# A change to a kernel

A Trainium2 kernel in raw Bass. Each change is traced through the code before it is run; then its result is given, and at the end why.

## The inputs

From the reference program:

~~~python
D_MODEL = 1024
BATCH = 1
SEQ = 256
DEPTH = 1
SSM_EXPAND = 2
D_INNER = SSM_EXPAND * D_MODEL
SSM_HEAD_DIM = 64
SSM_HEADS = D_INNER // SSM_HEAD_DIM
SSM_GROUPS = 4
SSM_STATE = 128
SSM_CONV = 4
SSM_CHUNK = 128
D_CONV = D_INNER + 2 * SSM_GROUPS * SSM_STATE
ATT_HEADS = 16
ATT_HEAD_DIM = 64
ATT_KV_GROUPS = 4
ATT_HPG = ATT_HEADS // ATT_KV_GROUPS
ATT_WIDTH = ATT_HEADS * ATT_HEAD_DIM
KV_WIDTH = ATT_KV_GROUPS * ATT_HEAD_DIM
CMP_BLOCK = 32
CMP_STRIDE = 16
CMP_HIDDEN = 256
SLC_BLOCK = 64
SLC_TOPK = 16
WINDOW = 512
ATT_Q_BLOCK = 64
FORCE_BONUS = 1000.0
N_BRANCH = 2
EPS = 1e-6
NEG_INF = -1e30
IN_SIZES = (D_INNER, D_CONV, SSM_HEADS, ATT_WIDTH, 6 * KV_WIDTH, 3 * ATT_HEADS, ATT_WIDTH, N_BRANCH * D_MODEL)
IN_SPLITS = tuple(int(v) for v in np.cumsum(IN_SIZES)[:-1])
IN_TOTAL = int(sum(IN_SIZES))
kernel_name = 'hybrid_ssd_nsa_griffin_block'
_drawn_inputs = setup_inputs
def setup_inputs(seed: int = 0) -> dict:
    key = jax.random.key(seed)
    ks = jax.random.split(key, 24)
    nl = DEPTH
    def nrm(k, shape, sd):
        return jax.random.normal(k, shape, jnp.float32) * sd
    dt0 = jnp.exp(jax.random.uniform(ks[9], (nl, SSM_HEADS), jnp.float32, math.log(1e-3), math.log(1e-1)))
    fan_cmp = CMP_BLOCK * ATT_HEAD_DIM
    return {
        'x': nrm(ks[0], (BATCH, SEQ, D_MODEL), 1.0),
        'c': nrm(ks[1], (BATCH, D_MODEL), 1.0),
        'w_ada': nrm(ks[2], (nl, D_MODEL, 3 * D_MODEL), 0.5 * D_MODEL ** -0.5),
        'b_ada': nrm(ks[3], (nl, 3 * D_MODEL), 0.01),
        'g_pre': 1.0 + nrm(ks[4], (nl, D_MODEL), 0.05),
        'g_post': 1.0 + nrm(ks[5], (nl, D_MODEL), 0.05),
        'w_in': nrm(ks[6], (nl, D_MODEL, IN_TOTAL), D_MODEL ** -0.5),
        'conv_w': nrm(ks[7], (nl, SSM_CONV, D_CONV), SSM_CONV ** -0.5),
        'conv_b': nrm(ks[8], (nl, D_CONV), 0.01),
        'dt_bias': dt0 + jnp.log(-jnp.expm1(-dt0)),
        'a_log': jnp.log(jax.random.uniform(ks[10], (nl, SSM_HEADS), jnp.float32, 1.0, 16.0)),
        'd_skip': 1.0 + nrm(ks[11], (nl, SSM_HEADS), 0.1),
        'g_ssm_norm': 1.0 + nrm(ks[12], (nl, D_INNER), 0.05),
        'w_ssm_out': nrm(ks[13], (nl, D_INNER, D_MODEL), D_INNER ** -0.5),
        'cmp_pos_k': nrm(ks[14], (nl, CMP_BLOCK, ATT_HEAD_DIM), 0.1),
        'cmp_w1_k': nrm(ks[15], (nl, fan_cmp, CMP_HIDDEN), fan_cmp ** -0.5),
        'cmp_w2_k': nrm(ks[16], (nl, CMP_HIDDEN, ATT_HEAD_DIM), CMP_HIDDEN ** -0.5),
        'cmp_pos_v': nrm(ks[17], (nl, CMP_BLOCK, ATT_HEAD_DIM), 0.1),
        'cmp_w1_v': nrm(ks[18], (nl, fan_cmp, CMP_HIDDEN), fan_cmp ** -0.5),
        'cmp_w2_v': nrm(ks[19], (nl, CMP_HIDDEN, ATT_HEAD_DIM), CMP_HIDDEN ** -0.5),
        'w_nsa_out': nrm(ks[20], (nl, ATT_WIDTH, D_MODEL), ATT_WIDTH ** -0.5),
        'w_out': nrm(ks[21], (nl, D_MODEL, D_MODEL), D_MODEL ** -0.5),
    }
def setup_inputs(seed=0):
    import zlib
    import numpy as np
    out = dict(_drawn_inputs(seed))
    spreads = {}
    factors = {'b_ada': 4.38,
     'conv_b': 8.0,
     'd_skip': 2.923,
     'g_ssm_norm': 2.891,
     'cmp_pos_k': 64.0,
     'cmp_pos_v': 6.157,
     'cmp_w1_k': 5.192,
     'cmp_w2_k': 5.071}
    for name, (base, spread) in spreads.items():
        noise = np.random.default_rng([zlib.crc32(name.encode()), seed]).standard_normal(out[name].shape)
        drawn = base * np.exp(spread * noise) if base else spread * noise
        out[name] = jnp.asarray(drawn.astype(out[name].dtype))
    for name, factor in factors.items():
        out[name] = (out[name] * factor).astype(out[name].dtype)
    return out
~~~

## The kernel

This version passes the check below. Parts that the changes do not touch are left out, as marked.

~~~python
import numpy as np
import concourse.bass as bass
from concourse import mybir
P = 128
SEQ, D_MODEL = 256, 1024
D_INNER, SSM_HEADS, HEAD_DIM, SSM_GROUPS, STATE, CHUNK = 2048, 32, 64, 4, 128, 128
ATT_HEADS, KV_GROUPS, HPG = 16, 4, 4
CMP_BLOCK, CMP_STRIDE, CMP_HIDDEN = 32, 16, 256
N_CMP = (SEQ - CMP_BLOCK) // CMP_STRIDE + 1
EPS = 1e-6
NEG = -1e30
KT = D_MODEL // P
NCHUNK = SEQ // CHUNK
HPC = SSM_HEADS // SSM_GROUPS
QUADS = SSM_HEADS // 4
TPG = 4
D_CONV = D_INNER + 2 * SSM_GROUPS * STATE
OFF_Z = 0
OFF_X = D_INNER
OFF_B = OFF_X + D_INNER
OFF_C = OFF_B + SSM_GROUPS * STATE
OFF_DT = OFF_X + D_CONV
OFF_Q = OFF_DT + SSM_HEADS
OFF_KV = OFF_Q + ATT_HEADS * HEAD_DIM
OFF_GATE = OFF_KV + 6 * KV_GROUPS * HEAD_DIM
OFF_ZA = OFF_GATE + 3 * ATT_HEADS
OFF_MG = OFF_ZA + ATT_HEADS * HEAD_DIM
GATE_ROW = 64
PAIRS = ((("dtg", 0), ("b", 0)), (("kc", 0), ("b", 1)), (("kc", 1), ("b", 2)), (("vc", 0), ("b", 3)), (("vc", 1), ("c", 0)))
PAIR_READ = (PAIRS[0], (("b", 1),), (("kc", 0), ("kc", 1), ("b", 2)), (("b", 3),), (("vc", 0), ("vc", 1), ("c", 0)))
HALF_K = KT // 2
GATE_FROM = 7
# ... lines 33 to 53 left out
UNITS = weight_units()
NATIVE = ("w1k", "w1v")
CONV = ("b", "c", "x")
LAST_PART = {"w1k": 3, "w1v": 3, "ssm": 1, "ag": 8, "pair": 1}
def tiles_done(u):
    kind, j, part = UNITS[u]
    if part != LAST_PART.get(kind, 0):
        return ()
    return PAIR_READ[j] if kind == "pair" else ((kind, j),)
LAST_UNIT = {tile: u for u in range(len(UNITS)) for tile in tiles_done(u)}
def schedule():
    after = {}
    def put(u, *steps):
        after.setdefault(u, []).extend(steps)
# ... lines 68 to 82 left out
        last = g == SSM_GROUPS - 1
# ... lines 84 to 109 left out
    def after_tile(n, *steps):
        put(tiles[n], *steps)
# ... lines 112 to 140 left out
STEPS, LATE_STEPS = schedule()
SPLIT_IDX, NATIVE_IDX, TILE_IDX = {}, {}, {}
# ... lines 143 to 150 left out
SPLIT_UNITS = sorted(SPLIT_IDX)
T_STEPS = ("dtT", "acs", "cb", "xt", "ea", "ssq", "hidT", "kcp", "vcp", "vt", "cs", "ct", "pt")
T_IDX, S_IDX, Y_IDX = {}, {}, {}
for _s in STEPS:
    if _s[0] in T_STEPS:
        for _n in range(2 if _s[0] == "pt" else 1):
# ... lines 157 to 169 left out
    elif _kind in ("z", "za", "w1k", "w1v"):
        TH_IDX[(_kind, _j)] = len(TH_IDX)
PAR = {}
def _par(name, n):
    PAR[name] = (PAR["end"][1] if "end" in PAR else 0, (PAR["end"][1] if "end" in PAR else 0) + n)
    PAR["end"] = (0, PAR[name][1])
for _name, _n in (("c", KT), ("conv_w", 96), ("conv_b", 24), ("dt_bias", 1), ("g_pre", 8), ("g_post", 8), ("b_ada", 24),
                  ("g_ssm", 16), ("d_skip", 16), ("a_log", SSM_HEADS), ("pos_k", 32), ("pos_v", 32)):
    _par(_name, _n)
CST = {}
def _cst(name, n):
    CST[name] = (CST["end"][1] if "end" in CST else 0, (CST["end"][1] if "end" in CST else 0) + n)
    CST["end"] = (0, CST[name][1])
for _name, _n in (("ident", P), ("ones", P), ("tri", P), ("tri_strict", P), ("mask_sl", P), ("mask_qk", P),
                  ("onehot", SSM_HEADS)):
    _cst(_name, _n)
G_BANKS = 3
BANKS = ("gemm0", "gemm1", "gemm2", "score0", "score1", "small1", "y_or_o")
HOME = {("dtg", 0): ("gemm0", 0), ("b", 0): ("gemm0", 1), ("b", 1): ("gemm1", 0), ("b", 2): ("gemm2", 0),
        ("b", 3): ("score0", 0), ("c", 0): ("score1", 0), ("kc", 0): ("small1", 0), ("kc", 1): ("small1", 1),
        ("vc", 0): ("y_or_o", 0), ("vc", 1): ("y_or_o", 1)}
SECOND_HALVES = [tile for tile in HOME if HOME[tile][1]]
FIRST_HALVES = [tile for tile in HOME if tile not in SECOND_HALVES and (HOME[tile][0], 1) in HOME.values()]
BEFORE, _n = {}, 0
# ... lines 194 to 200 left out
RAW_SLOTS, HI_SLOTS, LO_SLOTS = 7, 4, 4
H_POOL = (2, 6)
H_DVE = tuple(k for k in range(KT) if k not in H_POOL)
EARLY_SPLITS = range(len(PAIRS), 17)
OUT_K = 2
OUT_N = 512
AHEAD = LO_SLOTS - 1
def lo_share(n):
    return 8 if UNITS[SPLIT_UNITS[n]][0] in ("x", "z") else 6
def lo_rests(n):
    return sum(1 for m in range(n + 1) if lo_share(m) < 8)
def build(nc, xT, x_tok, par_in, cst_in, alibi_q, alibi_k, w_ada1, w2_dram, cbias_dram, wpack, gate_bias, g_post_rows, out):
    f32, f32r, bf16 = mybir.dt.float32, mybir.dt.float32r, mybir.dt.bfloat16
    ALU, ACT, AX = mybir.AluOpType, mybir.ActivationFunctionType, mybir.AxisListType
    cursor = [(nc.sbuf_base + 63) // 64 * 64]
    def place(name, shape, dt, at=None):
        size = (int(np.prod(shape[1:])) * (2 if dt == bf16 else 4) + 63) // 64 * 64
        off = cursor[0] if at is None else at
        if at is None:
            cursor[0] += size
        return nc.alloc_sbuf_tensor_at(name, shape, dt, offset=off)
    MOD = place("mod", [P, 16], f32)
    EPSC = place("eps_columns", [P, 3], f32)
    AB = place("ada_scale", [P, 16], f32)
    cursor[0] += 128
    h_at = cursor[0]
    HH = place("h_hi", [P, KT, SEQ], f32r)
    HL = place("h_lo", [P, KT, SEQ], f32r)
    RAW = place("w_raw", [P, RAW_SLOTS, 1024], f32)
    cursor[0] += 64
    WH = place("w_hi", [P, HI_SLOTS, 1024], f32r)
    WL = place("w_lo", [P, LO_SLOTS, 1024], f32r)
    SM = place("softmax_small", [P, 2, 4, 4], f32)
    cursor[0] += 384
    ag_at = cursor[0]
    AG = place("ada_gate_products", [P, D_MODEL], f32)
    PR = place("params", [P, PAR["end"][1]], f32)
    CS = place("consts", [P, CST["end"][1]], f32)
    IDB = place("ident_bf16", [P, P], bf16)
    MSL = place("mask_sl_bf16", [P, P], bf16)
    MQK = place("mask_qk_bf16", [P, P], bf16)
    CW = place("conv_half", [P, 120], f32)
    GATE = place("att_gate", [P, 2, ATT_HEADS, 3], f32)
    ys_at = cursor[0]
    F0 = place("dt_gate_T", [P, SEQ], f32)
    DTT = place("dt_gate_tok", [P, 2, P], f32)
    DT = place("dt", [P, 2, SSM_HEADS], f32)
    DTW = place("dt_work", [P, 6, 2, SSM_HEADS], f32)
    ADT4 = place("adt4", [P, 2, 4, SSM_HEADS], f32)
    TP = place("acs_rows", [P, 2, P], f32)
    ST = place("acs_cols", [P, 3, P], f32r)
    AEX = place("exp_a_log", [P, SSM_HEADS], f32)
    cursor[0] = ys_at + 8192
    YS = place("y_ssm_out", [P, 8, SEQ], f32, at=ys_at)
    z_at = cursor[0]
    Z = place("z_gate_then_y", [P, 16, SEQ], f32)
    YNH = place("ynorm_hi", [P, 16, SEQ], f32r, at=z_at)
    YNL = place("ynorm_lo", [P, 16, SEQ], f32r)
    ZA = place("z_att_then_o", [P, 8, SEQ], f32)
    q_at = cursor[0]
    QS = place("q_hi_lo", [P, ATT_HEADS, SEQ], f32r)
    KH = place("k_hi", [P, KV_GROUPS, 2, SEQ], f32r)
    KL = place("k_lo", [P, KV_GROUPS, 2, SEQ], f32r)
    V = place("v", [P, 2, 2, KV_GROUPS, HEAD_DIM], f32)
# ... lines 265 to 267 left out
    ADA = place("w_ada_shift_scale", [P, 2, KT, 1024], f32, at=z_at)
    XT = place("x_T", [P, KT, SEQ], f32, at=over_at)
    HF = place("h", [P, KT, SEQ], f32, at=over_at + 8 * kb)
    SQX = place("x_sq", [P, KT, SEQ], f32, at=over_at + 8 * kb)
    RX = place("rstd_x", [P, 2, SEQ], f32, at=over_at + 16 * kb)
    ROWS = place("ada_rows", [P, 512], f32, at=over_at + 18 * kb)
    XG = place("x_conv_T", [P, 2, TPG, SEQ], f32, at=q_at)
    BTT = place("b_T", [P, 4, SEQ], f32, at=q_at + 8 * kb)
    CTT = place("c_T", [P, 4, SEQ], f32, at=q_at + 12 * kb)
    XDT = place("x_dt", [P, 2, HPC, HEAD_DIM], f32, at=q_at + 18 * kb)
    CB = place("cb_T", [P, 3, 4, P], f32, at=q_at + 22 * kb)
    HI4 = place("acs_hi", [P, 3, P], f32r, at=over_at + 24 * kb)
    MV = place("seg_moving", [P, 2, 4, P], f32r, at=over_at)
    EX = place("decay", [P, 2, 4, P], f32, at=over_at + 4 * kb)
    MM = place("cb_decay", [P, 2, 4, P], f32, at=over_at + 8 * kb)
    EA = place("decay_across", [P, 4, P], f32, at=over_at + 12 * kb)
    CE = place("cb_decay_across", [P, 4, P], f32, at=over_at + 14 * kb)
    SQ = place("y_sq", [P, 4, SEQ], f32, at=over_at + 16 * kb)
    YT = place("y_tmp", [P, 2, SEQ], f32, at=ag_at)
    SQS = place("y_sq_sums", [P, SSM_GROUPS, SEQ], f32, at=q_at + 28 * kb)
    RN = [place("rstd_y01", [P, 2, SEQ], f32, at=q_at + 32 * kb), place("rstd_y23", [P, 2, SEQ], f32, at=ag_at + 2 * kb)]
    BLK = place("cmp_blocks", [P, 2, 16, KV_GROUPS * N_CMP], f32, at=over_at + 24 * kb)
    KVC = place("kv_cmp_T", [P, 4, SEQ], f32, at=over_at + 32 * kb)
    HID = place("cmp_hidden", [P, 2, CMP_HIDDEN], f32, at=over_at + 36 * kb)
    HVR = place("hid_v_T", [P, 2, KV_GROUPS, 4, 32], f32, at=over_at + 38 * kb)
    ACC = place("conv_acc", [P, 2, SEQ], f32, at=over_at + 42 * kb)
    TH = place("tanh_tmp", [P, 2, SEQ], f32, at=over_at + 44 * kb)
    HIDK = place("hid_k_T", [P, 2, 60], f32, at=over_at + 46 * kb)
    KC = place("k_cmp_hi_lo", [P, KV_GROUPS, 32], f32r, at=over_at + 46 * kb + 512)
    W2 = place("w_compress_2", [P, 384], f32, at=over_at)
    CBI = place("cmp_bias_and_valid", [P, 544], f32, at=over_at + 28 * kb)
    MT = place("merge_tanh", [P, 16, SEQ], f32, at=over_at)
    CSW = place("cmp_scores", [P, 2, ATT_HEADS, 16], f32, at=ys_at + 4 * kb)
    CSM = place("cmp_small", [P, 3, 2, ATT_HEADS], f32, at=ys_at + 6 * kb)
    E = place("probs", [P, 2, 2, 384], f32, at=over_at + 16 * kb)
    PT = place("probs_T", [P, 2, 2, 384], f32, at=over_at + 22 * kb)
    PC = place("cmp_probs", [P, 2, ATT_HEADS, 32], f32, at=ys_at)
    PCT = place("cmp_probs_T", [P, KV_GROUPS, SEQ], f32, at=over_at + 28 * kb)
    VC = place("v_cmp", [P, KV_GROUPS, 2, P], f32, at=over_at + 32 * kb)
    ALQ = place("alibi_q", [P, ATT_HEADS * SEQ], bf16, at=over_at + 36 * kb)
    ALK = place("alibi_k", [P, 2, SEQ], bf16, at=over_at + 49 * kb)
    Q2 = place("q_hi_and_alibi", [P, 2, SEQ], f32r, at=over_at + 47 * kb)
    VT = place("v_T", [P, 2, SEQ], f32, at=over_at + 44 * kb)
    OH = place("o_hi", [P, 8, SEQ], f32r, at=h_at)
    OL = place("o_lo", [P, 8, SEQ], f32r, at=h_at + 8 * kb)
    MH = place("merged_hi", [P, 8, SEQ], f32r, at=z_at)
    ML = place("merged_lo", [P, 8, SEQ], f32r, at=z_at + 8 * kb)
    MTMP = place("merge_tmp", [P, 2, 2, SEQ], f32, at=over_at + 16 * kb)
    GPR = place("g_post_rows", [P, D_MODEL], f32, at=q_at)
    GR = place("gate_rows", [P, D_MODEL], f32, at=q_at + 4 * kb)
    SQO = place("out_sq", [P, 2, 2, OUT_N], f32, at=q_at + 8 * kb)
    OG = place("out_tok", [P, 2, D_MODEL], f32, at=q_at + 16 * kb)
    SSO = place("out_sq_sums", [P, 2, 2], f32, at=q_at + 24 * kb)
    RO = place("rstd_out", [P, 2, 3], f32, at=q_at + 24 * kb + 64)
    XR = place("x_residual", [P, 2, D_MODEL], f32, at=over_at + 28 * kb)
    def par(name, lo=0, hi=None):
        a, b = PAR[name]
        return PR[:, a + lo:(b if hi is None else a + hi)]
    def cst(name, lo=0, hi=None):
        a, b = CST[name]
        return CS[:, a + lo:(b if hi is None else a + hi)]
    GB = [nc.alloc_psum_tensor(f"gemm{i}", [P, 512], f32) for i in range(G_BANKS)]
    SB = [nc.alloc_psum_tensor(f"score{i}", [P, 512], f32) for i in range(2)]
    TB = [nc.alloc_psum_tensor(f"small{i}", [P, 512], f32) for i in range(2)]
    YB = nc.alloc_psum_tensor("y_or_o", [P, 512], f32)
    sems = {}
    def sem(name):
        if name not in sems:
            sems[name] = nc.alloc_semaphore(name)
        return sems[name]
# ... lines 338 to 345 left out
    t_full, t_free, s_full, s_free = ([sem(f"{n}{b}") for b in range(2)] for n in ("t_full", "t_free", "s_full", "s_free"))
# ... lines 347 to 349 left out
    consts_made, zeros, bank_zeroed = sem("consts_made"), sem("zeros"), sem("bank_zeroed")
# ... lines 351 to 355 left out
    mv_done, ce_done, ypre_done, ysq_done, ysum_done, recip_done, ynf_done, ynh_done, yn_done = map(
        sem, ("mv", "ce", "ypre", "ysq", "ysum", "recip", "ynf", "ynh", "yn"))
    mm_done = [sem("mm0"), sem("mm1")]
    blk_done = [sem("blk0"), sem("blk1")]
    kl_alibi, q2_done, kch_done, kh_done, qh_done, cs_sub, cs_exp, pc_done, max_done, p_done, oh_done, o_split = map(
        sem, ("kl_alibi", "q2", "kch", "kh", "qh", "cs_sub", "cs_exp", "pc", "max", "p", "oh", "o_split"))
    ag_done, ag_in, g_post_in, mf_done, mh_done, ml_done, eps_made = map(
# ... lines 363 to 366 left out
    def conv_index(kind, j):
        return {"b": j, "c": 4 + j, "x": 8 + j}[kind]
    def conv_src(kind, j):
        return {"x": j, "b": 16 + j, "c": 20 + j}[kind]
    def conv_dst(kind, j):
        return {"b": BTT, "c": CTT}[kind][:, j, :] if kind != "x" else XG[:, (j // TPG) % 2, j % TPG, :]
    ada_sums, ada_cols = TB[0][:, 0:256], TB[0][:, 256:512]
    zeroed = ["hid_v", "v_cmp", "k_cmp", "p_cmp", "q2", "k_lo"]
    def shift(k):
        o = KT * (k // HALF_K) + k % HALF_K
        return MOD[:, o:o + 1]
    def wait_zeros(eng, name):
        eng.wait_ge(zeros, zeroed.index(name) + 1)
    def wait_small_full(eng, key):
        eng.wait_ge(t_full[T_IDX[key] % 2], T_IDX[key] // 2 + 1)
    def wait_small_out(eng, key):
        eng.wait_ge(t_free[T_IDX[key] % 2], T_IDX[key] // 2 + 1)
    def wait_tile_full(eng, tile):
        u = LAST_UNIT[tile]
        if u in SPLIT_IDX:
            eng.wait_ge(unit_mm, SPLIT_IDX[u] + 1)
        else:
            eng.wait_ge(native_mm, NATIVE_IDX[u] + 1)
# ... lines 390 to 393 left out
    def home(tile):
        bank, half = HOME[tile]
        return bank_of[bank][:, SEQ * half:SEQ * half + SEQ]
    def freed(tile):
        return g_free[HOME[tile]]
    def wait_tile_out(eng, tile):
        if tile in out_count:
            eng.wait_ge(freed(tile), out_count[tile])
        else:
            eng.wait_ge(gated, TH_IDX[tile] + 1)
    def wait_y_full(eng, key):
        eng.wait_ge(y_full, Y_IDX[key] + 1)
    def wait_y_out(eng, key):
        eng.wait_ge(y_free, Y_IDX[key] + 1)
    def compress_blocks(eng, e, b, g):
# ... lines 409 to 413 left out
        for n in range(2):
            for half in range(2):
                r = PR[rows, pos + 16 * half + n:pos + 16 * half + 16:2].unsqueeze(2).to_broadcast([64, 8, N_CMP])
                e.tensor_tensor(BLK[64 * n:64 * n + 64, b, 8 * half:8 * half + 8, N_CMP * g:N_CMP * (g + 1)],
                                kv[:, n, :, half:half + N_CMP], r, ALU.add).then_inc(blk_done[b], 1)
                if b:
                    eng.wait_ge(blk_done[b], 4 * g + 2 * n + half + 1)
    with nc.Block() as block:
        @block.sync
# ... lines 423 to 474 left out
        def _(pe):
# ... lines 476 to 480 left out
                last = nc.tensor.matmul(YB[:, 0:SEQ], cst("ones"), SQX[:, k, :], start=(k == 0), stop=(k == KT - 1))
            last.then_inc(ssx_full, 1)
            def ada_rows(s):
                for k in range(KT):
                    if k % 2 == 0:
                        pe.wait_ge(ada_in[HALF_K * s + k // 2], 16)
                    for j in range(4):
                        last = nc.tensor.matmul(ada_sums[32 * j:32 * j + 1, :], par("c", k, k + 1),
                                                ADA[:, s, k, 256 * j:256 * j + 256], start=(k == 0), stop=(k == KT - 1))
                last.then_inc(ada_full, 1)
            def ada_columns(s):
                pe.wait_ge(rows_done, s + 1)
                for m in range(2):
                    o = 256 * s + P * m
                    last = nc.tensor.transpose(ada_cols[:, P * m:P * m + P], ROWS[:, o:o + P], ident)
                last.then_inc(modT_full, 1)
# ... lines 497 to 500 left out
            def begin_small(key):
                n = T_IDX[key]
                if n >= 2:
                    pe.wait_ge(t_free[n % 2], n // 2)
                return TB[n % 2]
            def end_small(ins, key):
                ins.then_inc(t_full[T_IDX[key] % 2], 1)
# ... lines 508 to 528 left out
            def weight_unit(u):
# ... lines 530 to 568 left out
                if kind in NATIVE:
                    b = 0 if kind == "w1k" else 1
                    pe.wait_ge(w_in[u % RAW_SLOTS], 16 * (u // RAW_SLOTS + 1))
                    if part == 0:
                        pe.wait_ge(blk_done[b], 16)
                    for r in range(4):
                        rows = slice(64 * (r % 2), 64 * (r % 2) + 60)
# ... lines 576 to 603 left out
            for step in STEPS:
# ... lines 605 to 646 left out
                elif what == "seg":
                    n = S_IDX[step]
                    for c in range(2):
                        if n >= 1:
                            pe.wait_ge(s_free[c], n)
                        if i == 0 and c == 0:
                            pe.wait_ge(cols_ready, 6)
                            pe.wait_ge(consts_made, 5)
                        if i == 0:
                            wait_tile_out(pe, ("c", 0) if c else ("b", 3))
                        pe.wait_ge(mv_done, 4 * (i + 1))
                        mv = MV[:, c, :, :].rearrange("p j l -> p (j l)")
                        nc.tensor.matmul(SB[c][:, :], ST[:, c, :], mv, start=True, stop=False)
                        last = nc.tensor.matmul(SB[c][:, :], IDB[:], MSL[:].unsqueeze(1).to_broadcast([P, 4, P]),
                                                start=False, stop=True)
                        last.then_inc(s_full[c], 1)
                elif what == "ea":
                    key = step + (0,)
# ... lines 665 to 668 left out
                elif what == "y":
# ... lines 670 to 672 left out
                    else:
                        wait_tile_out(pe, ("vc", 0))
                        wait_tile_out(pe, ("vc", 1))
                    pe.wait_ge(mm_done[0], i + 1)
                    pe.wait_ge(mm_done[1], i + 1)
                    pe.wait_ge(ce_done, i + 1)
                    wait_small_out(pe, ("xt", (g, 1), 0))
# ... lines 680 to 694 left out
                    last = nc.tensor.matmul(bank[:, :], cst("ones"), SQS[:, 2 * i:2 * i + 2, :].rearrange("p g l -> p (g l)"),
                                            start=True, stop=True)
# ... lines 697 to 754 left out
                elif what == "sc":
                    n = S_IDX[step]
                    if i == 0:
                        for tile in (("ks", 0), ("ks", 1), ("kw", 0), ("kw", 1)):
                            wait_tile_out(pe, tile)
                        pe.wait_ge(kl_alibi, 1)
                    pe.wait_ge(q2_done, i + 1)
                    for qt in range(2):
                        pe.wait_ge(s_free[qt], n)
                        nk = P * (qt + 1)
                        o = SB[qt][:, 0:2 * nk].rearrange("p (b k) -> p b k", b=2)
# ... lines 766 to 804 left out
                elif what == "agB":
                    pe.wait_ge(y_free, Y_IDX[step])
                    pe.wait_ge(ag_done, KT)
                    nc.tensor.matmul(YB[:, :], cst("ones"), AG[:, OUT_N * i:OUT_N * i + OUT_N],
                                     start=True, stop=True).then_inc(y_full, 1)
            for t in range(2):
                for q in range(4):
# ... lines 812 to 815 left out
        def _(act):
            def split_hi(n):
                u = SPLIT_UNITS[n]
                act.wait_ge(w_in[u % RAW_SLOTS], 16 * (u // RAW_SLOTS + 1))
                if n >= HI_SLOTS:
                    act.wait_ge(unit_mm, n - HI_SLOTS + 1)
                nc.scalar.copy(WH[:, n % HI_SLOTS, :], RAW[:, u % RAW_SLOTS, :]).then_inc(hi_ready, 1)
            def tanh_half(tile, src, rows=P):
                k = TH_IDX[tile]
                if k >= 2:
                    act.wait_ge(gated, k - 1)
                nc.scalar.activation(TH[0:rows, k % 2, :], src, ACT.Tanh, scale=0.5).then_inc(th_full, 1)
            def square_out(half, t):
                nc.scalar.activation(SQO[:, half, t, :], (SB, TB)[half][t][:, :], ACT.Square,
                                     accum_out=SSO[:, half, t:t + 1]).then_inc(osq_done, 1)
            pending = []
            def read_out(tile):
# ... lines 833 to 844 left out
                if kind in CONV:
                    ci, col = conv_index(kind, j), conv_src(kind, j)
                    if ci >= 2:
                        act.wait_ge(gated, max(v for k, v in TH_IDX.items() if k[0] in CONV and conv_index(*k) == ci - 2) + 1)
                    nc.scalar.activation(ACC[:, ci % 2, :], bank, ACT.Identity, bias=CW[:, 96 + col:97 + col],
                                         scale=CW[:, 4 * col + 3:4 * col + 4]).then_inc(conv_acc, 1)
# ... lines 851 to 885 left out
                elif kind == "mg":
                    nc.scalar.activation(MT[:, j, :], bank, ACT.Tanh, scale=0.5).then_inc(freed(tile), 1)
                elif kind == "nsa":
                    act.wait_ge(mf_done, j + 1)
# ... lines 890 to 897 left out
            act.wait_ge(ssx_full, 1)
            nc.scalar.activation(RX[:, 0, :], YB[:, 0:SEQ], ACT.Sqrt, bias=EPSC[:, 0:1], scale=1.0 / D_MODEL).then_inc(rx_done, 1)
            split_hi(0)
            def copy_rows(s):
                act.wait_ge(ada_full, s + 1)
                nc.scalar.copy(ROWS[:, 256 * s:256 * s + 256], ada_sums).then_inc(rows_done, 1)
            def make_h_hi(s):
                act.wait_ge(ab_done, s + 1)
                for k in range(HALF_K * s, HALF_K * (s + 1)):
                    nc.scalar.activation(HH[:, k, :], XT[:, k, :], ACT.Identity, bias=shift(k),
                                         scale=AB[:, k:k + 1]).then_inc(h_hi, 1)
            def moving_rows(quad):
                for j in range(4):
                    head = 4 * quad + j
                    nc.scalar.activation(MV[:, :, j, :], TP[:], ACT.Identity,
                                         scale=cst("onehot", head, head + 1)).then_inc(mv_done, 1)
            copy_rows(0)
            split_hi(1)
# ... lines 916 to 920 left out
            for step in LATE_STEPS:
# ... lines 922 to 942 left out
                elif what == "dtT":
# ... lines 944 to 946 left out
                    nc.scalar.activation(GATE[:], DTT[:, :, GATE_ROW:GATE_ROW + 48].rearrange("p c (h n) -> p c h n", n=3),
                                         ACT.Tanh, scale=0.5).then_inc(gate_tanh, 1)
                elif what == "dtE":
                    nc.scalar.activation(AEX[:], par("a_log"), ACT.Exp).then_inc(a_exp, 1)
                    act.wait_ge(abs_done, 1)
                    nc.scalar.activation(DTW[:, 2], DTW[:, 0], ACT.Exp, scale=-1.0).then_inc(dt_exp, 1)
                elif what == "dtL":
                    act.wait_ge(dt_u, 1)
                    nc.scalar.activation(DTW[:, 4], DTW[:, 3], ACT.Ln).then_inc(dt_ln, 1)
                    act.wait_ge(dt_ln, 1)
                    nc.scalar.activation(DTW[:, 5], DTW[:, 4], ACT.Exp, scale=-1.0).then_inc(dt_inv, 1)
                elif what == "acs":
                    wait_small_full(act, key)
                    nc.scalar.copy(HI4[:], bank[:, 0:3 * P].rearrange("p (c l) -> p c l", c=3)).then_inc(hi4_done, 1)
                elif what == "cb":
                    wait_small_full(act, key)
                    nc.scalar.copy(CB[:, i, :, :].rearrange("p g l -> p (g l)"), bank[:, :]).then_inc(release, 1)
                    if i == 0:
                        act.wait_ge(cols_ready, 6)
                        act.wait_ge(cst2_in_s, 16)
                        moving_rows(0)
                elif what == "seg":
                    n = S_IDX[step]
                    for c in range(2):
                        act.wait_ge(s_full[c], n + 1)
                        if i >= 1:
                            act.wait_ge(mm_done[c], i)
                        nc.scalar.activation(EX[:, c, :, :].rearrange("p j l -> p (j l)"), SB[c][:, :],
                                             ACT.Exp).then_inc(s_free[c], 1)
                elif what == "ea":
                    wait_small_full(act, key)
                    if i >= 1:
                        act.wait_ge(ce_done, i)
                    nc.scalar.activation(EA[:].rearrange("p j l -> p (j l)"), bank[:, :], ACT.Exp).then_inc(release, 1)
                    if i + 1 < QUADS:
                        moving_rows(i + 1)
# ... lines 983 to 987 left out
                elif what == "ssq":
                    wait_small_full(act, key)
                    nc.scalar.activation(RN[i].rearrange("p g l -> p (g l)"), bank[:, :], ACT.Sqrt,
                                         bias=EPSC[:, 1:2], scale=SSM_GROUPS / D_INNER).then_inc(release, 1)
                elif what == "ynhi":
                    act.wait_ge(ynf_done, i + 1)
# ... lines 994 to 1019 left out
                elif what == "cs" and i == 1:
                    act.wait_ge(cs_sub, 1)
                    nc.scalar.activation(CSW[:], CSW[:], ACT.Exp).then_inc(cs_exp, 1)
                elif what == "ct":
                    wait_small_full(act, key)
                    nc.scalar.copy(PCT[:, 2 * i:2 * i + 2, :].rearrange("p g q -> p (g q)"), bank[:, :]).then_inc(release, 1)
                elif what == "ex":
# ... lines 1027 to 1029 left out
                    for qt in range(2):
                        act.wait_ge(max_done, 2 * i + qt + 1)
                        nk = P * (qt + 1)
                        for b in range(2):
                            c = 2 * qt + b
                            last = nc.scalar.activation(E[:, k, b, P * qt:P * qt + nk], SB[qt][:, nk * b:nk * b + nk], ACT.Exp,
                                                        bias=SM[:, k, 0, c:c + 1], accum_out=SM[:, k, 1, c:c + 1])
                        last.then_inc(s_free[qt], 1)
                elif what == "pt":
                    wait_small_full(act, key)
# ... lines 1040 to 1050 left out
            for t in range(2):
# ... lines 1052 to 1055 left out
                nc.scalar.activation(RO[:, t, 1:2], SSO[:, 1, t:t + 1], ACT.Sqrt, bias=RO[:, t, 0:1],
                                     scale=1.0 / D_MODEL).then_inc(std_done, 1)
        @block.vector
        def _(dve):
            count = [0]
            def link(ins):
                count[0] += 1
                ins.then_inc(dve_seq, 1)
                dve.wait_ge(dve_seq, count[0])
            def split_lo(n):
                u = SPLIT_UNITS[n]
                dve.wait_ge(hi_ready, n + 1)
                if n >= LO_SLOTS:
                    dve.wait_ge(unit_mm, n - LO_SLOTS + 1)
                c = P * lo_share(n)
                nc.vector.tensor_tensor(WL[:, n % LO_SLOTS, 0:c], RAW[:, u % RAW_SLOTS, 0:c], WH[:, n % HI_SLOTS, 0:c],
                                        ALU.subtract).then_inc(lo_ready, 1)
            def gate(tile, out_ap, src, rows=P):
                k = TH_IDX[tile]
                dve.wait_ge(th_full, k + 1)
                if tile[0] in CONV:
                    wait_tile_out(dve, tile)
                nc.vector.scalar_tensor_tensor(out_ap, TH[0:rows, k % 2, :], 1.0, src, ALU.add, ALU.mult).then_inc(gated, 1)
            def ada_gate(k):
                u = UNITS.index(("ag", 0, k))
                dve.wait_ge(w_in[u % RAW_SLOTS], 16 * (u // RAW_SLOTS + 1))
                raw = RAW[:, u % RAW_SLOTS, :]
                if k == 0:
                    dve.wait_ge(ag_in, 16)
                else:
                    dve.wait_ge(ag_done, k)
                nc.vector.scalar_tensor_tensor(AG[:], raw, par("c", k, k + 1), AG[:], ALU.mult, ALU.add).then_inc(ag_done, 1)
            def gate_out(half, t):
                if half == 0 and t == 0:
                    wait_y_out(dve, ("agB", 1))
                dve.wait_ge(osq_done, 2 * half + t + 1)
                cols = slice(OUT_N * half, OUT_N * half + OUT_N)
                nc.vector.tensor_tensor(OG[:, t, cols], (SB, TB)[half][t][:, :], GR[:, cols], ALU.mult).then_inc(og_done, 1)
# ... lines 1094 to 1168 left out
            def scale_x(s):
                k = slice(HALF_K * s, HALF_K * (s + 1))
                link(nc.vector.tensor_tensor(XT[:, k, :], XT[:, k, :], RX[:, 1, :].unsqueeze(1).to_broadcast([P, HALF_K, SEQ]),
                                             ALU.mult))
            def h_lo(k):
                dve.wait_ge(h_hi, k + 1)
                if k in H_POOL:
                    dve.wait_ge(h_f32_pool, H_POOL.index(k) + 1)
                else:
                    dve.wait_ge(h_f32, H_DVE.index(k) + 1)
                nc.vector.tensor_tensor(HL[:, k, :], HF[:, k, :], HH[:, k, :], ALU.subtract).then_inc(h_ready, 1)
# ... lines 1180 to 1208 left out
            for step in LATE_STEPS:
# ... lines 1210 to 1229 left out
                elif what == "acs":
                    dve.wait_ge(hi4_done, 1)
                    dve.wait_ge(adt_done, 2)
                    dve.wait_ge(consts_made, 5)
                    acs = bank[:, 0:2 * P].rearrange("p (c l) -> p c l", c=2)
                    to_end = bank[:, 2 * P:3 * P]
                    nc.vector.tensor_copy(TP[0:32], HI4[0:32, 0:2]).then_inc(cols_ready, 1)
                    nc.vector.tensor_tensor(TP[32:64], acs[32:64], HI4[32:64, 0:2], ALU.subtract).then_inc(cols_ready, 1)
                    nc.vector.tensor_copy(ST[64:96, 0:2], HI4[64:96, 0:2]).then_inc(cols_ready, 1)
                    nc.vector.tensor_tensor(ST[96:128, 0:2], acs[96:128], HI4[96:128, 0:2], ALU.subtract).then_inc(cols_ready, 1)
                    nc.vector.tensor_scalar(ST[64:96, 2], HI4[64:96, 2].bitcast(f32), -1.0, None, ALU.mult).then_inc(cols_ready, 1)
                    nc.vector.tensor_tensor(ST[96:128, 2], HI4[96:128, 2], to_end[96:128], ALU.subtract).then_inc(cols_ready, 1)
                    nc.vector.tensor_copy(EPSC[0:1, 2:3], bank[0:1, 0:1]).then_inc(release, 1)
                elif what == "xt":
# ... lines 1244 to 1250 left out
                elif what == "seg":
                    dve.wait_ge(s_free[0], S_IDX[step] + 1)
                    if i >= 1:
                        wait_y_full(dve, ("y", i - 1))
                    wait_small_out(dve, ("cb", 0, 0))
                    nc.vector.tensor_tensor(MM[:, 0, :, :], EX[:, 0, :, :], CB[:, 0, i // 2, :].unsqueeze(1).to_broadcast([P, 4, P]),
                                            ALU.mult).then_inc(mm_done[0], 1)
                elif what == "y":
                    wait_y_full(dve, step)
                    for t in (2 * i, 2 * i + 1):
# ... lines 1261 to 1310 left out
                elif what == "sc":
                    n, k = S_IDX[step], i % 2
                    for qt in range(2):
                        dve.wait_ge(s_full[qt], n + 1)
                        nk = P * (qt + 1)
                        nc.vector.tensor_reduce(SM[:, k, 0, 2 * qt:2 * qt + 2], SB[qt][:, 0:2 * nk].rearrange("p (b n) -> p b n", b=2),
                                                AX.X, ALU.max, negate=True).then_inc(max_done, 1)
                elif what == "ps":
                    n, k = S_IDX[("sc", i)], i % 2
                    dve.wait_ge(s_free[0], n + 1)
                    dve.wait_ge(s_free[1], n + 1)
                    link(nc.vector.reciprocal(SM[:, k, 2, :], SM[:, k, 1, :]))
                    link(nc.vector.tensor_tensor(SM[:, k, 3, :].rearrange("p (t b) -> p t b", t=2),
# ... lines 1324 to 1363 left out
        def _(pool):
            made, made_rest = [0], [0]
            def link(ins):
                made[0] += 1
                ins.then_inc(pool_seq, 1)
                pool.wait_ge(pool_seq, made[0])
            nc.gpsimd.memset(EPSC[:, 0:1], EPS).then_inc(eps_made, 1)
            nc.gpsimd.memset(EPSC[:, 1:2], 4.0 * EPS).then_inc(eps_made, 1)
            for n, (ap, value) in enumerate(((ST[0:64].bitcast(f32), 1.0), (TP[64:128], -1.0))):
                nc.gpsimd.memset(ap, value).then_inc(consts_made, 1)
                pool.wait_ge(consts_made, n + 1)
            def make_h(s):
                pool.wait_ge(ab_done, s + 1)
                for k in H_POOL:
                    if k // HALF_K == s:
                        nc.gpsimd.tensor_scalar(HF[:, k, :], XT[:, k, :], AB[:, k:k + 1], shift(k), ALU.mult,
                                                ALU.add).then_inc(h_f32_pool, 1)
            def split_lo_rest(n):
                u, c = SPLIT_UNITS[n], P * lo_share(n)
                if c == 1024:
                    return
                made_rest[0] = lo_rests(n)
                pool.wait_ge(hi_ready, n + 1)
                if n >= LO_SLOTS:
                    pool.wait_ge(unit_mm, n - LO_SLOTS + 1)
                nc.gpsimd.tensor_tensor(WL[:, n % LO_SLOTS, c:1024], RAW[:, u % RAW_SLOTS, c:1024], WH[:, n % HI_SLOTS, c:1024],
                                        ALU.subtract).then_inc(lo_rest_ready, 1)
# ... lines 1391 to 1394 left out
            for step in STEPS:
# ... lines 1396 to 1400 left out
                elif what == "ada2":
                    make_h(1)
                    pool.wait_ge(cst_in_s, 16)
                    pool.wait_ge(cst2_in_s, 16)
                    nc.gpsimd.tensor_copy(IDB[:], cst("ident")).then_inc(consts_made, 1)
                    nc.gpsimd.tensor_copy(MSL[:], cst("mask_sl")).then_inc(consts_made, 1)
                    nc.gpsimd.tensor_copy(MQK[:], cst("mask_qk")).then_inc(consts_made, 1)
                elif what == "dtA":
                    wait_small_out(pool, ("dtT", 0, 0))
# ... lines 1410 to 1430 left out
                elif what == "seg":
                    pool.wait_ge(s_free[1], S_IDX[step] + 1)
                    if i >= 1:
                        wait_y_full(pool, ("y", i - 1))
                    wait_small_out(pool, ("cb", 1, 0))
                    nc.gpsimd.tensor_tensor(MM[:, 1, :, :], EX[:, 1, :, :], CB[:, 1, i // 2, :].unsqueeze(1).to_broadcast([P, 4, P]),
                                            ALU.mult).then_inc(mm_done[1], 1)
                elif what == "ysum":
                    pool.wait_ge(ysq_done, i + 1)
                    link(nc.gpsimd.tensor_tensor(SQ[:, 0:2, :], SQ[:, 0:2, :], SQ[:, 2:4, :], ALU.add))
                    nc.gpsimd.tensor_tensor(SQS[:, i, :], SQ[:, 0, :], SQ[:, 1, :], ALU.add).then_inc(ysum_done, 1)
                elif what == "ea":
                    wait_small_out(pool, key)
                    g = i // 2
                    wait_small_out(pool, ("cb", 2, 0))
                    nc.gpsimd.tensor_tensor(CE[:], EA[:], CB[:, 2, g, :].unsqueeze(1).to_broadcast([P, 4, P]),
                                            ALU.mult).then_inc(ce_done, 1)
# ... lines 1448 to 1451 left out
                elif what == "clear":
                    nc.gpsimd.memset(HVR[:], 0.0).then_inc(zeros, 1)
                    pool.wait_ge(blk_done[0], 16)
                    nc.gpsimd.memset(VC[:], 0.0).then_inc(zeros, 1)
                    nc.gpsimd.memset(KC[:].bitcast(f32), 0.0).then_inc(zeros, 1)
# ... lines 1457 to 1475 left out
def host_constants():
# ... lines 1477 to 1483 left out
    valid = (dist >= 0) & (np.arange(16) < N_CMP)[None, None, :]
    bias = np.where(valid[:, :, None, :], -slopes[None, None, :, None] * dist[:, :, None, :], f(NEG)).astype(f)
    parts = {"ident": np.eye(P), "tri": i[:, None] <= i[None, :], "tri_strict": i[:, None] > i[None, :],
             "ones": np.ones((P, P)), "mask_sl": np.where(i[None, :] < i[:, None], NEG, 0.0),
             "mask_qk": np.where(i[None, :] > i[:, None], NEG, 0.0), "onehot": onehot}
    consts = np.concatenate([np.asarray(parts[n], f).reshape(P, -1) for n in CST if n != "end"], axis=1)
    cmp_bias = np.concatenate([bias.reshape(P, -1), valid.reshape(P, -1).astype(f)], axis=1)
    def bf16_bits(v):
        out, rest = [], v.astype(f)
        for _ in range(3):
            bits = rest.view(np.uint32) & np.uint32(0xFFFF0000)
            out.append((bits >> 16).astype(np.uint16))
            rest = (rest - bits.view(f)).astype(f)
        return out
# ... lines 1498 to 1510 left out
    def cols(v, n):
        return v.reshape(n, P).T
    def tile_of(m):
        k, n = m.shape
        return m.reshape(k // P, P, n // P, P).transpose(2, 1, 0, 3)
# ... lines 1516 to 1564 left out
def kernel(**inputs):
# ... lines 1566 to 1569 left out
    for name, a in lay_out(inputs).items():
        a = np.ascontiguousarray(a)
        arrays[f"in_{name}"] = a
        args.append(nc.dram_tensor(f"in_{name}", a.shape, mybir.dt.from_np(a.dtype), kind="ExternalInput").ap())
    out = nc.dram_tensor("out_tok_dram", (P, 2, D_MODEL), mybir.dt.float32, kind="ExternalOutput").ap()
# ... lines 1575 to 1579 left out
~~~

## The check

Each version is built for the chip and then run in the instruction-level simulator with its race detector on. The run must end, and the outputs must be finite and agree with the reference within bounds. A version can fail by a data race, a semaphore race, a deadlock, NaN or inf, wrong values, a read of memory that it has not written, or a refusal by the build. The simulator fills memory that was never written with NaN and refuses most reads of bytes that still belong to an earlier tile. The race detector takes semaphore waits and drains, with what follows from them, as order. Queue order serves between TensorE's matmuls and transposes, except in the row-tile case below; on another engine it does not order a compute instruction's write after an earlier compute instruction's read, whatever the distance. It also counts as data races, when nothing orders them, two engines on one PSUM bank and 32-partition quadrant, reads included; two matmuls from different row tiles of one tiling mode into one bank and quadrant; and two Pool instructions in which different Q7 cores both read or both write the same 16 partitions, the cores being counted from each operand's start partition. A wait on an engine's compute instruction covers its earlier compute instructions. Most reads of SBUF or PSUM bytes last written under another tensor's name are refused, padding included.

## Change 1, to the kernel above

~~~diff
--- before.py
+++ after.py
@@ -180,7 +180,7 @@
 def _cst(name, n):
     CST[name] = (CST["end"][1] if "end" in CST else 0, (CST["end"][1] if "end" in CST else 0) + n)
     CST["end"] = (0, CST[name][1])
-for _name, _n in (("ident", P), ("ones", P), ("tri", P), ("tri_strict", P), ("mask_sl", P), ("mask_qk", P),
+for _name, _n in (("ident", P), ("ones", P), ("tri", P), ("tri_strict", P), ("keep", P), ("mask_qk", P),
                   ("onehot", SSM_HEADS)):
     _cst(_name, _n)
 G_BANKS = 3
@@ -237,7 +237,7 @@
     PR = place("params", [P, PAR["end"][1]], f32)
     CS = place("consts", [P, CST["end"][1]], f32)
     IDB = place("ident_bf16", [P, P], bf16)
-    MSL = place("mask_sl_bf16", [P, P], bf16)
+    cursor[0] += 256
     MQK = place("mask_qk_bf16", [P, P], bf16)
     CW = place("conv_half", [P, 120], f32)
     GATE = place("att_gate", [P, 2, ATT_HEADS, 3], f32)
@@ -356,7 +356,7 @@
     mv_done, ce_done, ypre_done, ysq_done, ysum_done, recip_done, ynf_done, ynh_done, yn_done = map(
         sem, ("mv", "ce", "ypre", "ysq", "ysum", "recip", "ynf", "ynh", "yn"))
     mm_done = [sem("mm0"), sem("mm1")]
-    blk_done = [sem("blk0"), sem("blk1")]
+    blk_done, cb_masked, relu_done = [sem("blk0"), sem("blk1")], sem("cb_masked"), sem("relu")
     kl_alibi, q2_done, kch_done, kh_done, qh_done, cs_sub, cs_exp, pc_done, max_done, p_done, oh_done, o_split = map(
         sem, ("kl_alibi", "q2", "kch", "kh", "qh", "cs_sub", "cs_exp", "pc", "max", "p", "oh", "o_split"))
     ag_done, ag_in, g_post_in, mf_done, mh_done, ml_done, eps_made = map(
@@ -651,14 +651,12 @@
                             pe.wait_ge(s_free[c], n)
                         if i == 0 and c == 0:
                             pe.wait_ge(cols_ready, 6)
-                            pe.wait_ge(consts_made, 5)
+                            pe.wait_ge(consts_made, 2)
                         if i == 0:
                             wait_tile_out(pe, ("c", 0) if c else ("b", 3))
                         pe.wait_ge(mv_done, 4 * (i + 1))
                         mv = MV[:, c, :, :].rearrange("p j l -> p (j l)")
-                        nc.tensor.matmul(SB[c][:, :], ST[:, c, :], mv, start=True, stop=False)
-                        last = nc.tensor.matmul(SB[c][:, :], IDB[:], MSL[:].unsqueeze(1).to_broadcast([P, 4, P]),
-                                                start=False, stop=True)
+                        last = nc.tensor.matmul(SB[c][:, :], ST[:, c, :], mv, start=True, stop=True)
                         last.then_inc(s_full[c], 1)
                 elif what == "ea":
                     key = step + (0,)
@@ -758,6 +756,7 @@
                         for tile in (("ks", 0), ("ks", 1), ("kw", 0), ("kw", 1)):
                             wait_tile_out(pe, tile)
                         pe.wait_ge(kl_alibi, 1)
+                        pe.wait_ge(consts_made, 4)
                     pe.wait_ge(q2_done, i + 1)
                     for qt in range(2):
                         pe.wait_ge(s_free[qt], n)
@@ -971,8 +970,13 @@
                         act.wait_ge(s_full[c], n + 1)
                         if i >= 1:
                             act.wait_ge(mm_done[c], i)
-                        nc.scalar.activation(EX[:, c, :, :].rearrange("p j l -> p (j l)"), SB[c][:, :],
-                                             ACT.Exp).then_inc(s_free[c], 1)
+                        decay = EX[:, c, :, :].rearrange("p j l -> p (j l)")
+                        if c == 0:
+                            nc.scalar.activation(decay, SB[c][:, :], ACT.Exp).then_inc(s_free[c], 1)
+                            continue
+                        nc.scalar.activation(decay, SB[c][:, :], ACT.Relu, scale=-1.0).then_inc(relu_done, 1)
+                        act.wait_ge(relu_done, i + 1)
+                        nc.scalar.activation(decay, decay, ACT.Exp, scale=-1.0).then_inc(s_free[c], 1)
                 elif what == "ea":
                     wait_small_full(act, key)
                     if i >= 1:
@@ -1230,7 +1234,7 @@
                 elif what == "acs":
                     dve.wait_ge(hi4_done, 1)
                     dve.wait_ge(adt_done, 2)
-                    dve.wait_ge(consts_made, 5)
+                    dve.wait_ge(consts_made, 2)
                     acs = bank[:, 0:2 * P].rearrange("p (c l) -> p c l", c=2)
                     to_end = bank[:, 2 * P:3 * P]
                     nc.vector.tensor_copy(TP[0:32], HI4[0:32, 0:2]).then_inc(cols_ready, 1)
@@ -1252,9 +1256,10 @@
                     dve.wait_ge(s_free[0], S_IDX[step] + 1)
                     if i >= 1:
                         wait_y_full(dve, ("y", i - 1))
-                    wait_small_out(dve, ("cb", 0, 0))
-                    nc.vector.tensor_tensor(MM[:, 0, :, :], EX[:, 0, :, :], CB[:, 0, i // 2, :].unsqueeze(1).to_broadcast([P, 4, P]),
-                                            ALU.mult).then_inc(mm_done[0], 1)
+                    dve.wait_ge(cb_masked, 1)
+                    nc.vector.scalar_tensor_tensor(MM[:, 0, :, :], EX[:, 0, :, :], 2.0,
+                                                   CB[:, 0, i // 2, :].unsqueeze(1).to_broadcast([P, 4, P]), ALU.min,
+                                                   ALU.mult).then_inc(mm_done[0], 1)
                 elif what == "y":
                     wait_y_full(dve, step)
                     for t in (2 * i, 2 * i + 1):
@@ -1403,7 +1408,6 @@
                     pool.wait_ge(cst_in_s, 16)
                     pool.wait_ge(cst2_in_s, 16)
                     nc.gpsimd.tensor_copy(IDB[:], cst("ident")).then_inc(consts_made, 1)
-                    nc.gpsimd.tensor_copy(MSL[:], cst("mask_sl")).then_inc(consts_made, 1)
                     nc.gpsimd.tensor_copy(MQK[:], cst("mask_qk")).then_inc(consts_made, 1)
                 elif what == "dtA":
                     wait_small_out(pool, ("dtT", 0, 0))
@@ -1432,9 +1436,13 @@
                     pool.wait_ge(s_free[1], S_IDX[step] + 1)
                     if i >= 1:
                         wait_y_full(pool, ("y", i - 1))
-                    wait_small_out(pool, ("cb", 1, 0))
+                    pool.wait_ge(cb_masked, 2)
                     nc.gpsimd.tensor_tensor(MM[:, 1, :, :], EX[:, 1, :, :], CB[:, 1, i // 2, :].unsqueeze(1).to_broadcast([P, 4, P]),
                                             ALU.mult).then_inc(mm_done[1], 1)
+                elif what == "cb" and i < 2:
+                    wait_small_out(pool, key)
+                    keep = cst("keep").unsqueeze(1).to_broadcast([P, SSM_GROUPS, P])
+                    nc.gpsimd.tensor_tensor(CB[:, i, :, :], CB[:, i, :, :], keep, ALU.mult).then_inc(cb_masked, 1)
                 elif what == "ysum":
                     pool.wait_ge(ysq_done, i + 1)
                     link(nc.gpsimd.tensor_tensor(SQ[:, 0:2, :], SQ[:, 0:2, :], SQ[:, 2:4, :], ALU.add))
@@ -1484,7 +1492,7 @@
     valid = (dist >= 0) & (np.arange(16) < N_CMP)[None, None, :]
     bias = np.where(valid[:, :, None, :], -slopes[None, None, :, None] * dist[:, :, None, :], f(NEG)).astype(f)
     parts = {"ident": np.eye(P), "tri": i[:, None] <= i[None, :], "tri_strict": i[:, None] > i[None, :],
-             "ones": np.ones((P, P)), "mask_sl": np.where(i[None, :] < i[:, None], NEG, 0.0),
+             "ones": np.ones((P, P)), "keep": i[None, :] >= i[:, None],
              "mask_qk": np.where(i[None, :] > i[:, None], NEG, 0.0), "onehot": onehot}
     consts = np.concatenate([np.asarray(parts[n], f).reshape(P, -1) for n in CST if n != "end"], axis=1)
     cmp_bias = np.concatenate([bias.reshape(P, -1), valid.reshape(P, -1).astype(f)], axis=1)
~~~

### Trace

**Step 1. The hunks in order.**
- `CST`: the name `mask_sl` becomes `keep`, same place and width (128 columns).
- `MSL` is removed. `cursor[0] += 256` takes its place (128 bf16 = 256 bytes), so later offsets stay.
- Semaphores `cb_masked` and `relu_done` are added.
- PE `seg`: the consts wait goes 5 to 2, and one matmul into `SB[c]` replaces two.
- PE `sc`: new wait `consts_made` >= 4.
- ACT `seg`: c=0 keeps a plain Exp. c=1 becomes Relu, a wait, then an in-place Exp on `EX[:, 1]`.
- DVE `acs`: the consts wait goes 5 to 2.
- DVE `seg`: waits on `cb_masked` >= 1, then computes min(EX, 2) times `CB[:, 0]`.
- Pool `ada2`: the MSL copy goes.
- Pool `seg` waits on `cb_masked` >= 2, and a new Pool `cb` branch multiplies `CB[:, i]` by `keep` for i = 0, 1.
- Host: `keep` is `i[None, :] >= i[:, None]`.

**Step 2. Constants and space.** `_cst("keep", P)` starts at column 512, exactly where `mask_sl` was, and the host concatenates in `CST` order. The boolean array goes through `np.asarray(parts[n], f)`, so it becomes 0.0 and 1.0. The old mask put NEG where column < partition, and `keep` is zero on that same set. Net SBUF growth is zero. No remaining printed line names MSL.

**Step 3. Counts on `consts_made`.** Pool's increments are now ST memset 1, TP memset 2, IDB 3, MQK 4. PE `seg` reads `ST`, whose memset is number 1, and no longer reads IDB, so 2 is enough. DVE `acs` writes into ST and TP and waits for 2. ACT reads `TP[64:128]` in `moving_rows(0)` after `cols_ready` 6, which DVE raises after its wait for 2. PE `sc` needs IDB and MQK and now waits for 4. No printed wait still asks for 5; lines left out could hold one, and no guess is made.

**Step 4. Is an ordering lost with the weaker wait?** Reaching 5 once implied that Pool's `make_h(1)` had read `XT`. MV lies at `over_at` and EX at +4 KiB, over XT's 8 KiB (1 KiB per k). Pool reads XT at k = 2 and 6. ACT writes MV after `cols_ready` 6. In `h_lo`, DVE waits `h_f32_pool` >= 1 for k = 2 and >= 2 for k = 6 before the h product that `acs` depends on is complete. Both Pool reads are therefore behind DVE's `cols_ready` increments, and `dve.wait_ge(h_f32_pool, H_POOL.index(k) + 1)` replaces the lost edge. MM at +8 KiB lies over HF. Its Pool and DVE users come after `s_free` and `mv_done`, which derive from the same chain.

**Step 5. The in-place CB mask.** ACT's `cb` writes `CB[:, i]` and increments `release`. Pool runs `wait_small_out(pool, key)` first, the same form as the `ea` branch with its `key`. Pool's read and write follow ACT's write. Operands are [128, 4, 128] fp32 in SBUF, with `keep` broadcast over groups, and every start partition is 0, so Q7 cores keep their own partitions. The constants are covered by Pool's `cst_in_s` and `cst2_in_s` waits at `ada2`.

Increments: i=0 gives 1, i=1 gives 2, both from Pool, in order. DVE at quad 0 waits 1 and reads `CB[:, 0]`; Pool waits 2 and reads `CB[:, 1]`. The Trainium skill warns that consecutive Pool instructions are no barrier between cores; the wait on 2 supplies one here. At quads 4 and 7 the counts are already met, and `i // 2` = 2 and 3 index groups already masked. `CB[:, 2]`, read only by `ea`, is untouched, as cross-chunk terms require.

**Step 6. Could Pool block itself?** Pool's `seg` needs Pool's own `cb` 0 and 1 earlier in `STEPS`. ACT issues `moving_rows(0)` inside `cb` 0, and PE's `seg` 0 waits on it, so `cb` 0 comes first. The place of `cb` 1 is in `schedule`, which is partly left out. The new Pool wait is on an ACT copy whose own wait is on PE. Nothing printed forms a cycle.

**Step 7. The ACT pair for c=1.** Trip i=0: Relu of -x reads SB[1] and writes `EX[:, 1]`; `relu_done` becomes 1; ACT waits 1; Exp with scale -1 rewrites the same bytes and raises `s_free[1]`. Middle i=4: `mm_done[1]` >= 4 guards the overwrite, `relu_done` is 5. Last i=7: 8. `s_free` on the second instruction covers the Relu's PSUM read, so PE's next matmul into that bank is ordered. The result is exp(min(x, 0)), at most 1, finite. The removed second matmul had held the group's `stop`; now `start=True, stop=True` overwrites all 512 columns of one bank.

**Step 8. Does c=0 overflow?** Without the mask the exponent at column < partition is a positive sum of dt times |a|. With dt0 up to 0.1, a up to 16 and 128 tokens, some heads can pass 88, so `EX[:, 0]` may hold inf. Inf times a zero of CB would be NaN. The DVE instruction applies `ALU.min` with 2.0 first, then `ALU.mult`: min(inf, 2) = 2, and 2 times 0 = 0. Kept entries have a non-positive exponent up to rounding, so 2.0 leaves them alone. The operand form matches that of `gate`: tensor, immediate, tensor, two ops; both SBUF inputs start at partition 0.

The inf exists only in `EX[:, 0]`, whose sole printed reader is that instruction. The check's sentence asks for finite outputs; whether an inf in an intermediate buffer is refused is not settled by the code.

**Step 9. Values.** Kept entries equal the old ones, and masked entries are zero as exp(-1e30) gave. PE's `y` still waits `mm_done` for both halves.

**Step 10. Weighing.** Semaphore counts, aliases and mask orientation close. The riskiest new access is DVE's read of a possibly infinite `EX[:, 0]`, closed by the `ALU.min` against 2.0 ahead of the multiply. What remains is an inf refused on the way, and the unseen place of `cb` 1. The forecast is a pass, with E as the leading alternative.

Verdict before the run: it passes the check (chance of passing: 62 in 100).

### Result

The version produced NaN or inf.

~~~text
NonfiniteError: dt.float32@score0_set:[[512, 128], [1, 512]]_acted has 7890 nonfinite elements, 12.0391845703125%
~~~

## Trying a fix

Step 8 found this source and left it unsettled. `score0_set` with `_acted` and [1, 512] is the plain Exp of `SB[0]` into `EX[:, 0]`; the 7890 nonfinite elements are 12.04 percent of 128 x 512. The refusal comes before `ALU.min`, so the exponent itself must be clamped.

~~~diff
--- before.py
+++ after.py
@@ -972,9 +972,6 @@
                             act.wait_ge(mm_done[c], i)
                         decay = EX[:, c, :, :].rearrange("p j l -> p (j l)")
-                        if c == 0:
-                            nc.scalar.activation(decay, SB[c][:, :], ACT.Exp).then_inc(s_free[c], 1)
-                            continue
                         nc.scalar.activation(decay, SB[c][:, :], ACT.Relu, scale=-1.0).then_inc(relu_done, 1)
-                        act.wait_ge(relu_done, i + 1)
+                        act.wait_ge(relu_done, 2 * i + c + 1)
                         nc.scalar.activation(decay, decay, ACT.Exp, scale=-1.0).then_inc(s_free[c], 1)
                 elif what == "ea":
~~~

Both chunks now take exp(-relu(-x)), at most 1, so finite scores give no inf; masked entries still meet a zero in `CB`. `relu_done` rises twice per quad, and 2 * i + c + 1 runs 1, 2 up to 16. `s_free[c]` still follows both ACT instructions, and `mm_done[c]` guards the overwrite. The `ALU.min` with 2.0 becomes harmless. The remaining risks are the unprinted place of `cb` 1 and an unprinted reader of the old constants, both judged small. Chance of passing: 85 in 100.

The patched version passed the check.

The run confirms that clamping the exponent in both chunks removes the refused inf, and that `2 * i + c + 1` counts `relu_done` without a race or a deadlock; the patched version was not run on a chip. The patch cures the fault. It gives up the single Exp for c=0, adding an ACT instruction and a wait there, and leaves the `ALU.min` with 2.0 needless.

## Why change 1 failed

The deciding rule comes from the message: ACT's own result must be finite, so a clamp one instruction later, on another engine, cannot help. Before the change, the matmul of `MSL` added -1e30 where column < partition, so Exp gave 0 on exactly the entries whose exponent is otherwise a positive sum.

On a chip (not run), min(inf, 2) times a zero of `CB` is 0 by ordinary arithmetic, so harm is not evident.

The trace in hindsight. Step 8 went wrong, and step 10 with it. Step 8 found the inf in `EX[:, 0]`, then left open "whether an inf in an intermediate buffer is refused", and step 10 called the access closed by `ALU.min`. The check lists "NaN or inf" as a failure apart from its sentence on finite outputs, and the message settles it: an inf written by ACT already counts.

Step 7 had the contrast in hand: c=1 is clamped before Exp, c=0 after it. The patched version gives both chunks the form of c=1. The counts in steps 3 and 5 hold against the printed lines.

To carry over. When an additive mask before an Exp is replaced by a multiplicative mask after it, and the unmasked exponent can grow large enough to overflow, bound the Exp's input on the masked entries. A clamp on a later instruction does not stop the Exp's own result from being nonfinite.
